# A change to a kernel

A Trainium2 kernel in raw Bass. Each change is traced through the code before it is run; then its result is given, and at the end why.

## The inputs

From the reference program:

~~~python
D_MODEL = 1024
BATCH = 1
SEQ = 512
DEPTH = 1
BLOCK = 128
WINDOW = 128
H_A = 8
KV_A = 2
G_A = H_A // KV_A
DH_A = 64
H_B = 4
DH_B = 64
N_BUCKETS = 32
MAX_EXACT = N_BUCKETS // 2
REL_MAX_DIST = 128
N_BIAS_HEADS = H_A + H_B
N_EXPERTS = 32
TOP_K = 4
D_FF = D_MODEL
SWIGLU_ALPHA = 1.702
SWIGLU_LIMIT = 7.0
MOE_BLOCK = 128
NORM_EPS = 1e-6
SUBLN_EPS = 1e-5
QA_W = H_A * DH_A
KA_W = KV_A * DH_A
VA_W = KV_A * DH_A
QB_W = H_B * 2 * DH_B
KB_W = H_B * 2 * DH_B
VB_W = H_B * 2 * DH_B
SPLIT_SIZES = (QA_W, KA_W, VA_W, QB_W, KB_W, VB_W, D_MODEL, D_MODEL)
IN_W = QA_W + KA_W + VA_W + QB_W + KB_W + VB_W + 2 * D_MODEL
MIX_W = QA_W + H_B * 2 * DH_B
kernel_name = "hybrid_swa_sink_diffattn_moe_block"
_drawn_inputs = setup_inputs
def setup_inputs(seed: int = 0) -> dict:
    key = jax.random.key(seed)
    ks = jax.random.split(key, 22)
    nrm = jax.random.normal
    f32 = jnp.float32
    L, D, E, F = DEPTH, D_MODEL, N_EXPERTS, D_FF
    return {
        "x": nrm(ks[0], (BATCH, SEQ, D), f32),
        "c": nrm(ks[1], (BATCH, D), f32),
        "rel_bias_table": 0.2 * nrm(ks[2], (N_BUCKETS, N_BIAS_HEADS), f32),
        "w_ada": 0.5 * D ** -0.5 * nrm(ks[3], (L, D, 6 * D), f32),
        "b_ada": 0.01 * nrm(ks[4], (L, 6 * D), f32),
        "g_mix_pre": 1.0 + 0.05 * nrm(ks[5], (L, D), f32),
        "g_mix_post": 1.0 + 0.05 * nrm(ks[6], (L, D), f32),
        "g_ffn_pre": 1.0 + 0.05 * nrm(ks[7], (L, D), f32),
        "g_ffn_post": 1.0 + 0.05 * nrm(ks[8], (L, D), f32),
        "w_in": D ** -0.5 * nrm(ks[9], (L, D, IN_W), f32),
        "w_out": MIX_W ** -0.5 * nrm(ks[10], (L, MIX_W, D), f32),
        "attn_sinks": nrm(ks[11], (L, H_A), f32),
        "diff_lambda": 0.1 * nrm(ks[12], (L, 4, DH_B), f32),
        "diff_subln_g": 1.0 + 0.05 * nrm(ks[13], (L, 2 * DH_B), f32),
        "w_router": D ** -0.5 * nrm(ks[14], (L, D, E), f32),
        "b_router": 0.01 * nrm(ks[15], (L, E), f32),
        "w_gate_up": D ** -0.5 * nrm(ks[16], (L, E, D, 2 * F), f32),
        "b_gate_up": 0.01 * nrm(ks[17], (L, E, 2 * F), f32),
        "w_down": F ** -0.5 * nrm(ks[18], (L, E, F, D), f32),
        "b_down": 0.01 * nrm(ks[19], (L, E, D), f32),
    }
def setup_inputs(seed=0):
    import zlib
    import numpy as np
    out = dict(_drawn_inputs(seed))
    spreads = {}
    factors = {'g_ffn_post': 4.284,
     'attn_sinks': 6.561,
     'b_router': 3.691,
     'b_gate_up': 8.0,
     'b_down': 8.0}
    for name, (base, spread) in spreads.items():
        noise = np.random.default_rng([zlib.crc32(name.encode()), seed]).standard_normal(out[name].shape)
        drawn = base * np.exp(spread * noise) if base else spread * noise
        out[name] = __import__('jax').numpy.asarray(drawn.astype(out[name].dtype))
    for name, factor in factors.items():
        out[name] = (out[name] * factor).astype(out[name].dtype)
    return out
~~~

## The kernel

This version passes the check below. Parts that the changes do not touch are left out, as marked.

~~~python
import math
from contextlib import ExitStack
import numpy as np
import concourse.bass as bass
from concourse import mybir
F32 = mybir.dt.float32
F32R = mybir.dt.float32r
BF16 = mybir.dt.bfloat16
I32 = mybir.dt.int32
U32 = mybir.dt.uint32
ALU = mybir.AluOpType
ACT = mybir.ActivationFunctionType
AX_X = mybir.AxisListType.X
P = 128
D = 1024
KC = D // P
T = 512
TC = T // P
# ... lines 19 to 21 left out
N_BUCKETS, MAX_EXACT, REL_MAX = 32, 16, 128
E = 32
TOPK = 4
FF = D
ALPHA, LIMIT = 1.702, 7.0
EPS, EPS_SUB = 1e-6, 1e-5
# ... lines 28 to 34 stand in the diff
IN_FLIGHT, AHEAD = 4, 3
HALVES, SPL = 12, 4
MORE = 15
GATE_MAX = LIMIT / (1.0 + math.exp(-ALPHA * LIMIT))
REL = 2 * P + P
# ... lines 40 to 46 left out
def constants():
    ident = np.eye(P, dtype=np.float32)
    upper = np.triu(np.ones((P, P), np.float32), 1)
    dist = 255 - np.arange(REL)
    hot = (bucket(dist)[None, :] == np.arange(N_BUCKETS)[:, None])
    near = (dist >= 0) & (dist < P)
    causal = dist >= 0
    oh = np.zeros((N_BUCKETS + 1, 2, REL), np.float32)
    oh[:N_BUCKETS, 0], oh[N_BUCKETS, 0] = hot * near, ~near
    oh[:N_BUCKETS, 1], oh[N_BUCKETS, 1] = hot * causal, ~causal
    sel = np.tile(np.eye(E, E + 1, dtype=np.float32), (3, 1))
    pick = np.concatenate([np.eye(E, E + 2, 1, dtype=np.float32), np.triu(np.ones((E, E + 2), np.float32), 2)], 1)
# ... lines 59 to 66 stand in the diff
    with ctx:
        program(nc, ctx, x, c, rel_bias_table, w_ada, b_ada, g_mix_pre, g_mix_post, g_ffn_pre, g_ffn_post, w_in,
                w_out, attn_sinks, diff_lambda, diff_subln_g, w_router, b_router, w_gate_up, b_gate_up, w_down,
# ... lines 70 to 78 stand in the diff
    wide_d = dram("bias_vectors_repeated", (H_A + H_B, P, REL), F32)
# ... lines 80 to 86 stand in the diff
        return nc.alloc_sbuf_tensor_at(name, shape, dt, offset=base + off)
    raw = at("raw", [P, 4, HK, UN], F32, 0)
    whf = at("whf", [P, 2, HK, UN], F32R, 32 * KB)
# ... lines 90 to 92 left out
    s_sb = [at(f"s_sb{b}", [P, 1024], F32, off * KB) for b, off in enumerate((0, 4, 36, 40))]
    pt = at("pt", [P, 2, 1024], F32, 8 * KB)
    ota = at("ota", [P, H_A // 2, T], F32, 16 * KB)
# ... lines 96 to 102 stand in the diff
    x1s = at("x1s", [P, 2, D], F32, 36 * KB)
    h2s = at("h2s", [P, 2, D], F32, 44 * KB)
    h2t = at("h2t", [P, KC, P], F32, 52 * KB)
    junk = at("junk", [P, D], F32, 56 * KB)
    wr = at("wr", [P, KC, E], F32, 60 * KB)
# ... lines 108 to 118 stand in the diff
    ht = at("ht", [P, KC, T], F32, 124 * KB)
    hx = at("hx", [P, 2, D], F32, 144 * KB)
    mrow = at("mrow", [1, 4, UN], F32, 96 * KB)
# ... lines 122 to 130 left out
    oh = at("oh", [N_BUCKETS + 1, 2 * REL], F32, 178 * KB)
# ... lines 132 to 137 left out
    gpf = at("gpf", [P, D], F32, 201 * KB)
    grow3 = at("grow3", [P, D], F32, 44 * KB)
    xh = at("xh", [P, KC, P], F32R, 128 * KB)
    xl = at("xl", [P, KC, P], F32R, 132 * KB)
    ah = at("ah", [P, KC, P], F32R, 136 * KB)
    al = at("al", [P, KC, P], F32R, 140 * KB)
    actv = at("actv", [P, D], F32, 144 * KB)
# ... lines 145 to 151 stand in the diff
        t = at(name, shape, dt, small_at[0])
        small_at[0] += -(-n // 32) * 32
        assert base + small_at[0] <= 229344
# ... lines 155 to 163 stand in the diff
    nhalf = small("nhalf", [P, H_B], F32)
    cact = small("cact", [P, KC], F32)
    sinkb = small("sinkb", [P, H_A], F32)
# ... lines 167 to 174 left out
    rs1 = small("rs1", [P, 3, TC], F32)
# ... lines 176 to 182 left out
    NMX, MX, DSK, ESK, SUM, DEN, FAC = range(7)
    sn = at("sn", [P, 3, H_B], F32, 35 * KB + 512)
    r_at = [166 * KB]
    def route(name, shape, dt):
        n = int(np.prod(shape[1:])) * (2 if dt == BF16 else 4)
        t = at(name, shape, dt, r_at[0])
        r_at[0] += -(-n // 32) * 32
        assert r_at[0] <= 175 * KB
        return t
    lg = route("lg", [P, TC, E], F32)
    mv = route("mv", [P, TC, 8], F32)
    mi = route("mi", [P, TC, 8], U32)
    ef = route("ef", [P, TC, TOPK], F32)
    hot = route("hot", [P, TC, TOPK, E], F32)
    hotr = route("hotr", [P, TC, TOPK, E], F32)
    mask = route("mask", [P, TC, E], BF16)
# ... lines 199 to 210 stand in the diff
    wsum = route("wsum", [P, 2, TC], F32)
    self_ = route("self", [96, E + 1], F32)
# ... lines 213 to 216 left out
    ps = ctx.enter_context(nc.psum_tensor("ps", [P, 8, UN], F32))
    def sem(name):
        return ctx.enter_context(nc.semaphore(name))
    bmods_in = sem("bmods_in")
    c_in, x_in, gpre_in, small_in, bada_in = map(sem, ("c_in", "x_in", "gpre_in", "small_in", "bada_in"))
    oh_in, biasv_out, wide_out, toep_in, wo_in, ball_in, grow_in = map(
        sem, ("oh_in", "biasv_out", "wide_out", "toep_in", "wo_in", "ball_in", "grow_in"))
    raw_in = [sem(f"raw_in{s}") for s in range(4)]
    pool_set, one_set, csig_ready, cact_ready, ada_step, raw_used = map(
        sem, ("pool_set", "one_set", "csig_ready", "cact_ready", "ada_step", "raw_used"))
# ... lines 227 to 238 left out
    sig_gates, ya_ps, yb_ps, y1_ready, y2_ready, y_ready, yss_ready, yrs_step, yg_ready, x1_ready = map(
# ... lines 240 to 244 left out
    xr_in = [sem("xr_in0"), sem("xr_in1")]
    route_in, slot_init, route_step, rank_ps, dest_ready, slot_out, slot_in = map(
        sem, ("route_in", "slot_init", "route_step", "rank_ps", "dest_ready", "slot_out", "slot_in"))
    over_ready, nk_ps, nk_ready, wdiff_ready, wexp_ready = map(
        sem, ("over_ready", "nk_ps", "nk_ready", "wdiff_ready", "wexp_ready"))
# ... lines 250 to 255 stand in the diff
        return ap.rearrange("p a b -> p (a b)")
# ... lines 257 to 264 left out
        return bass.AP(tensor=src.tensor, offset=src.offset, ap=[[0, P], [1, n]])
    def total(count, i):
        return sum(count(u) for u in UNITS[:i + 1])
# ... lines 268 to 366 left out
    def attention_dve(dve):
# ... lines 368 to 400 left out
        def after(i):
# ... lines 402 to 419 left out
            nc.vector.scalar_tensor_tensor(dst[:, 0, :], dst[:, 1, :], st[:, w, DEN, 0:1], dst[:, 0, :], ALU.mult,
# ... lines 421 to 427 stand in the diff
                nc.vector.tensor_copy(bparts[:], ball[:]).then_inc(bias_step, 1)
                return
            cut, lo = ((False, 1), (False, 2), (True, 1), (True, 2), (False, 2), (True, 2))[n - 1]
            rows = slice(32 * lo, 32 * lo + 32)
# ... lines 432 to 461 left out
    def attention_act(act):
        def exps(i):
# ... lines 464 to 467 left out
            for m in range(dst.shape[1]):
                nc.scalar.activation(dst[:, m, :], dst[:, m, :], ACT.Exp, bias=st[:, w, NMX, m:m + 1],
                                     accum_out=st[:, w, SUM, m:m + 1]).then_inc(exp_ready, 1)
# ... lines 471 to 510 left out
    def merge_pe(pe):
# ... lines 512 to 559 left out
        pe.wait_ge(lg_ready, TC)
# ... lines 561 to 568 stand in the diff
        for t in range(TC):
            nc.scalar.activation(nat[:, t, UN:], nat[:, t, UN:], ACT.Sigmoid).then_inc(sig_gates, 1)
# ... lines 571 to 576 left out
        for t in range(TC):
# ... lines 578 to 580 left out
            square(x1s[:, t % 2, :], rs1[:, 0, t:t + 1])
            act.wait_ge(h2t_ps, t + 1)
# ... lines 583 to 594 stand in the diff
            dve.wait_ge(route_step, masks_done(t) - 2)
            nc.vector.tensor_tensor(hot[:, t, :, :], experts[:].unsqueeze(1).to_broadcast([P, TOPK, E]),
                                    ef[:, t, :].unsqueeze(2).to_broadcast([P, TOPK, E]), ALU.is_equal).then_inc(route_step, 1)
            dve.wait_ge(route_step, masks_done(t) - 1)
# ... lines 599 to 605 stand in the diff
                                    ALU.mult).then_inc(dest_step, 1)
            dve.wait_ge(dest_step, 2 * t + 1)
            nc.vector.tensor_reduce(rsel[:, TOPK * t:TOPK * (t + 1)], hotr[:, t, :, :], AX_X, ALU.add).then_inc(dest_step, 1)
# ... lines 609 to 614 stand in the diff
        nc.vector.tensor_copy(sel[:], self_[:]).then_inc(route_step, 1)
        dve.wait_ge(route_step, 3)
        for t in range(TC):
# ... lines 618 to 649 left out
            nc.vector.tensor_tensor(h2s[:, w, :], y1[:, w, :], shf[:], ALU.add).then_inc(h2_ready, 1)
# ... lines 651 to 653 left out
            nc.vector.tensor_tensor(lg[:, t, :], ps[:, 6, 0:E], brow[:], ALU.add).then_inc(lg_ready, 1)
# ... lines 655 to 662 stand in the diff
                                    ALU.is_gt).then_inc(over_ready, 1)
        dve.wait_ge(over_ready, NB - 1)
# ... lines 665 to 678 stand in the diff
        dve.wait_ge(nk_ready, 1)
        nc.vector.tensor_tensor(past[:], ends.unsqueeze(1).to_broadcast([1, MORE + 1, E]),
                                j_of.unsqueeze(2).to_broadcast([1, MORE + 1, E]), ALU.is_le).then_inc(plan_step, 1)
        dve.wait_ge(plan_step, 1)
        nc.vector.tensor_reduce(plan[:, 0, :], past[:], AX_X, ALU.add).then_inc(plan_step, 1)
# ... lines 684 to 702 left out
    def merge_pool(pool, power):
# ... lines 704 to 706 left out
        pool.dma_start(upperf[:], upper_c).then_inc(route_in, 16)
        pool.dma_start(experts[:], iota_c).then_inc(route_in, 16)
# ... lines 709 to 721 stand in the diff
        pool.wait_ge(slot_init, 16)
        for t in range(TC):
            power(rs[:, 2, t:t + 1], rs[:, 1, t:t + 1], yrs_step, 2 * t + 1)
            power(rs1[:, 2, t:t + 1], rs1[:, 1, t:t + 1], x1rs_step, 2 * t + 1)
# ... lines 726 to 731 stand in the diff
        sp.wait_ge(t_ps, len(UNITS))
# ... lines 733 to 748 left out
    half_used, wh_done, wl_done = map(sem, ("half_used", "wh_done", "wl_done"))
    rawm_in = raw_in + [sem(f"rawm_in{s}") for s in range(4, HALVES)]
# ... lines 751 to 757 stand in the diff
    def is_first(p):
        return isinstance(p, int) and p == 0
    def used(p, v):
        return N_D + v + 1 if is_first(p) else p * HALVES + (v + 1)
# ... lines 762 to 776 left out
    def planned_expert(eng, p):
        return eng.value_load(ptab[0:1, 0, bass.ds(p - (E - 2), 1)], min_val=0, max_val=E - 1)
    def planned_column(eng, p):
        return eng.value_load(ptab[0:1, 1, bass.ds(p - (E - 2), 1)], min_val=0, max_val=NB * (E + 2) - 1)
# ... lines 781 to 784 left out
    def further_passes(eng, count, body, j=0, d=E - 1):
# ... lines 786 to 791 left out
    def experts_sync(sp):
        sp.wait_ge(h2_ready, TC)
        load_half(sp, 0, gate_up_half(0, 0))
        load_half(sp, 1, gate_up_half(0, 1))
        sp.wait_ge(h2t_ps, TC)
        for w in range(2):
            sp.wait_ge(x1_out[w], 32)
            sp.wait_ge(h2_out[w], 32)
        def body(p, e, d):
            if is_first(p):
                for v in range(UP, N_GU):
                    if v == 6:
                        sp.wait_ge(lg_ps, TC)
                    load_half(sp, v, gate_up_half(e, v))
                for v in range(N_D):
                    load_half(sp, DOWN + v, down_half(e, v))
                return
            for v in range(N_GU):
                sp.wait_ge(half_used, used(p - 1, v))
                sp.sem_inc(passed, 1)
                load_half(sp, v, gate_up_half(e, v))
            if not (isinstance(p, int) and p == 1):
                for v in range(N_D):
                    sp.wait_ge(half_used, used(p - 1, DOWN + v))
                    sp.sem_inc(passed, 1)
                    load_half(sp, DOWN + v, down_half(d, v))
        first_passes(sp, body)
        count = further_blocks(sp)
        further_passes(sp, count, body)
        last = planned_expert(sp, count + (E - 1))
        for v in range(N_D):
# ... lines 823 to 828 stand in the diff
                ins = nc.tensor.transpose(TURNED[:, k // 4, (k % 4) * P:(k % 4 + 1) * P], src[:, k * P:(k + 1) * P], ident[:])
            ins.then_inc(done, 1)
# ... lines 831 to 839 left out
        def biased(banks, e, column):
# ... lines 841 to 854 stand in the diff
            if not is_first(p):
# ... lines 856 to 867 stand in the diff
                pe.wait_ge(nk_ready, 1)
# ... lines 869 to 891 stand in the diff
            if not first:
                act.wait_ge(half_used, used(p, v) - SPL)
            nc.scalar.activation(flat(wh[v % SPL][:]), flat(rawm[v][:]), ACT.Copy).then_inc(wh_done, 1)
# ... lines 895 to 909 left out
        def acts_high(p):
            act.wait_ge(at_done, p + 1)
            nc.scalar.activation(flat(ah[:]), flat(TURNED), ACT.Copy).then_inc(ah_done, 1)
        def outputs(p, halves_used, first=False):
# ... lines 914 to 924 stand in the diff
                if v == N_GU - 1:
                    gate(p)
                    tokens_high(p + 1)
            if not is_first(p):
                outputs(p - 1, used(p, HALVES - 1), first=isinstance(p, int) and p == 1)
            acts_high(p)
        first_passes(act, body)
# ... lines 932 to 937 stand in the diff
            nc.vector.tensor_tensor(flat(wl[v][:]), flat(rawm[v][:]), flat(wh[v % SPL][:]),
                                    ALU.subtract).then_inc(wl_done, 1)
# ... lines 940 to 946 left out
        def tokens_low(p):
            dve.wait_ge(xh_done, p + 1)
            nc.vector.tensor_tensor(flat(xl[:]), flat(TURNED), flat(xh[:]), ALU.subtract).then_inc(xl_done, 1)
        def acts_low(p):
# ... lines 951 to 957 stand in the diff
        def product(p):
            dve.wait_ge(u_ready, p + 1)
            dve.wait_ge(g_ready, p + 1)
            nc.vector.scalar_tensor_tensor(actv[:], actv[:], GATE_MAX, upv[:], ALU.min, ALU.mult).then_inc(act_ready, 1)
# ... lines 962 to 968 stand in the diff
                if v == 1 and not is_first(p):
# ... lines 970 to 980 left out
# ... lines 981 to 1078 stand in the diff
        def load(slot, g, src, n=UN):
            if not isinstance(g, int) or g >= 4:
                sp.wait_ge(raw_used, g - 3)
            sp.dma_start(raw[:, slot, :, 0:n], src).then_inc(raw_in[slot], 16)
# ... lines 1083 to 1103 left out
        for k in range(2):
# ... lines 1105 to 1112 stand in the diff
        act.dma_start(bmods[:], b_ada[0:1, 0:4 * UN]).then_inc(bmods_in, 16)
# ... lines 1114 to 1133 left out
        def split_high(m, slot, m_slot, arrivals, n=UN):
# ... lines 1135 to 1151 left out
        def unit(u, dst, last=False):
# ... lines 1153 to 1176 left out
    def _(pe):
# ... lines 1178 to 1247 left out
        def unit(u, transposed):
            for h in range(2):
                pe.wait_ge(raw_used, (10 if h == 0 else 12) + 4 * u)
                for q in range(4):
                    if h == 0:
                        pe.wait_ge(evac_done, 5 + 4 * u + q)
                    for k in range(HK):
                        kk = HK * h + k
# ... lines 1256 to 1279 left out
            spread(j, j - 4, latemod_ps if j % 2 else None)
# ... lines 1281 to 1287 stand in the diff
        nc.vector.memset(one[:], 1.0).then_inc(one_set, 1)
        nc.vector.memset(nhalf[:], -0.5).then_inc(one_set, 1)
        nc.vector.memset(tabx[N_BUCKETS:N_BUCKETS + 1, :], MASKED).then_inc(tab_ready, 1)
# ... lines 1291 to 1324 left out
        def split_low(m, slot, m_slot, n=UN):
# ... lines 1326 to 1351 left out
        def unit(u, last=False):
# ... lines 1353 to 1363 left out
        nc.vector.tensor_tensor(halves(gpm[:]), ps[:, 4:6, :], halves(grow1[:]), ALU.mult).then_inc(latemod_ready, 1)
        unit(N_W - 1, last=True)
        dve.wait_ge(latemod_ps, 3)
        nc.vector.scalar_tensor_tensor(halves(gf[:]), ps[:, 4:6, :], 1.0, halves(grow2[:]), ALU.add,
# ... lines 1368 to 1375 stand in the diff
        pool.dma_start(ident[:], ident_c).then_inc(small_in, 16)
        pool.dma_start(tabx[0:N_BUCKETS, :], rel_bias_table).then_inc(small_in, 16)
# ... lines 1378 to 1387 left out
        def power(dst, src, done, n):
            pool.wait_ge(done, n)
            nc.gpsimd.tensor_tensor(dst, src, nhalf[:, 0:src.shape[1]], ALU.pow).then_inc(done, 1)
# ... lines 1391 to 1401 left out
        pool.dma_start(wide_d, bass.AP(tensor=bias_d.tensor, offset=bias_d.offset,
                                       ap=[[REL, H_A + H_B], [0, P], [1, REL]])).then_inc(wide_out, 16)
# ... lines 1404 to 1411 left out
        pool.dma_start(toep[:, H_A:H_A + H_B, :], shifted(H_A, 1, H_B)).then_inc(toep_in, 16)
# ... lines 1413 to 1424 stand in the diff
def kernel(**inputs):
# ... lines 1426 to 1439 left out
~~~

## The check

Each version is built for the chip and then run in the instruction-level simulator with its race detector on. The run must end, and the outputs must be finite and agree with the reference within bounds. A version can fail by a data race, a semaphore race, a deadlock, NaN or inf, wrong values, a read of memory that it has not written, or a refusal by the build. The simulator fills memory that was never written with NaN and refuses most reads of bytes that still belong to an earlier tile. The race detector takes semaphore waits and drains, with what follows from them, as order. Queue order serves between TensorE's matmuls and transposes, except in the row-tile case below; on another engine it does not order a compute instruction's write after an earlier compute instruction's read, whatever the distance. It also counts as data races, when nothing orders them, two engines on one PSUM bank and 32-partition quadrant, reads included; two matmuls from different row tiles of one tiling mode into one bank and quadrant; and two Pool instructions in which different Q7 cores both read or both write the same 16 partitions, the cores being counted from each operand's start partition. A wait on an engine's compute instruction covers its earlier compute instructions. Most reads of SBUF or PSUM bytes last written under another tensor's name are refused, padding included.

## Change 1, to the kernel above

~~~diff
--- before.py
+++ after.py
@@ -28,7 +28,6 @@
 LAM_INIT = 0.8 - 0.6 * math.exp(0.0)
 QK_SCALE = DH ** -0.5
 MASKED = -1e30
-PAD_ROW = 1 << 20
 UN = 512
 HK = KC // 2
 NB = T // P
@@ -59,8 +58,11 @@
     iota_e = np.tile(np.arange(E, dtype=np.float32), (P, 1))
     tok = np.arange(TC)[None, :, None] * P + np.arange(P)[:, None, None]
     rows = (tok * TOPK + np.arange(TOPK)[None, None, :]).reshape(P, TC * TOPK).astype(np.int32)
-    rows = np.stack([rows // TOPK, rows], 2)
-    return ident, upper, oh.reshape(N_BUCKETS + 1, 2 * REL), sel, pick, iota_e, rows
+    rows = np.stack([rows // TOPK, 0 * rows], 2).astype(np.int32)
+    spare = np.stack([T + np.arange(T * E) // E % P, np.zeros(T * E)], 1).astype(np.int32)
+    unused = np.tile(np.stack([T + np.arange(P), np.zeros(P)], 1)[:, None, :], (1, NB * (E + 2), 1)).astype(np.int32)
+    tokens = np.tile(np.arange(T, dtype=np.float32), (P, 1))
+    return ident, upper, oh.reshape(N_BUCKETS + 1, 2 * REL), sel, pick, iota_e, rows, spare, unused, tokens
 def build(nc, x, c, rel_bias_table, w_ada, b_ada, g_mix_pre, g_mix_post, g_ffn_pre, g_ffn_post, w_in, w_out,
           attn_sinks, diff_lambda, diff_subln_g, w_router, b_router, w_gate_up, b_gate_up, w_down, b_down, out):
     ctx = ExitStack()
@@ -70,9 +72,9 @@
                 b_down, out)
 def program(nc, ctx, x, c, rel_bias_table, w_ada, b_ada, g_mix_pre, g_mix_post, g_ffn_pre, g_ffn_post, w_in, w_out,
             attn_sinks, diff_lambda, diff_subln_g, w_router, b_router, w_gate_up, b_gate_up, w_down, b_down, out):
-    ident_c, upper_c, oh_c, sel_c, pick_c, iota_c, rows_c = [
+    ident_c, upper_c, oh_c, sel_c, pick_c, iota_c, rows_c, spare_c, unused_c, tokens_c = [
         nc.inline_tensor(a, name=f"const_{n}").ap() for a, n in
-        zip(constants(), ("ident", "upper", "buckets", "sel", "pick", "experts", "rows"))]
+        zip(constants(), ("ident", "upper", "buckets", "sel", "pick", "experts", "rows", "spare_slots", "unused_slots", "tokens"))]
     def dram(name, shape, dt):
         return nc.dram_tensor(name, shape, dt, kind="Internal").ap()
     bias_d = dram("bias_vectors", (H_A + H_B, REL), F32)
@@ -80,7 +82,7 @@
     x1_d = dram("x_after_mixing", (T, D), F32)
     h2_d = dram("h_ffn", (T, D), F32)
     slot_d = dram("slot_rows", (T * E, 2), I32)
-    y_d = dram("expert_rows", (T * TOPK, D), F32)
+    sum_d = dram("expert_sums", (T + P, D), F32)
     base = 16512
     KB = 1024
     def at(name, shape, dt, off):
@@ -96,7 +98,7 @@
     otb = at("otb", [P, H_B, T], F32, 24 * KB)
     on = at("on", [P, H_B, P], F32, 32 * KB)
     osq = at("osq", [P, P], F32, 34 * KB)
-    ball = at("ball", [96, 3 * D], F32, 52 * KB)
+    ball = at("ball", [96, 2 * D], F32, 52 * KB)
     wo = at("wo", [P, KC, D], F32, 64 * KB)
     y1 = at("y1", [P, 2, D], F32, 0)
     y2 = at("y2", [P, 2, D], F32, 8 * KB)
@@ -108,11 +110,12 @@
     rawm = [at(f"rawm{s}", [P, 2, D], F32, 8 * s * KB) for s in range(HALVES)]
     wl = [at(f"wl{s}", [P, 2, D], F32R, 8 * s * KB) for s in range(HALVES)]
     wh = [at(f"wh{s}", [P, 2, D], F32R, (96 + 8 * s) * KB) for s in range(SPL)]
-    yt = at("yt", [P, 2, TOPK, D], F32, 0)
-    x1e = at("x1e", [P, 2, D], F32, 32 * KB)
-    yo = at("yo", [P, 2, D], F32, 40 * KB)
-    fin = at("fin", [P, 2, D], F32, 48 * KB)
-    junke = at("junke", [P, D], F32, 56 * KB)
+    sums = at("sums", [P, TC, D], F32, 32 * KB)
+    x1e = at("x1e", [P, TC, D], F32, 48 * KB)
+    yo = at("yo", [P, TC, D], F32, 64 * KB)
+    junke = at("junke", [P, D], F32, 80 * KB)
+    place = at("place", [P, T], F32, 189 * KB)
+    tokens = at("tokens", [P, T], F32, 191 * KB)
     qk = at("qk", [P, 12, T], F32, 96 * KB)
     ka2 = at("ka2", [P, KV_A, T], F32, 120 * KB)
     nat = at("nat", [P, TC, 5 * UN], F32, 124 * KB)
@@ -145,7 +148,10 @@
     upv = at("upv", [P, D], F32, 148 * KB)
     yb = at("yb", [P, D], F32, 152 * KB)
     xb = at("xb", [P, D], F32, 175 * KB)
-    bparts = at("bparts", [96, 3 * D], BF16, 180 * KB)
+    bparts = at("bparts", [96, 2 * D], BF16, 180 * KB)
+    bdn = at("bdn", [E, D], F32, 184 * KB)
+    hotT = at("hotT", [E, T], F32, 193 * KB)
+    inits = at("inits", [P, TC, D], F32, 136 * KB)
     small_at = [205 * KB]
     def small(name, shape, dt):
         n = int(np.prod(shape[1:])) * (2 if dt == BF16 else 4)
@@ -155,9 +161,10 @@
         return t
     ident = small("ident", [P, P], F32)
     stab = small("stab", [P, NB * (E + 2), 2], I32)
-    topw = small("topw", [P, TC * TOPK], F32)
+    stabf = stab[:].bitcast(F32)
     sel = small("sel", [96, E + 1], BF16)
     icur = small("icur", [P, 2], I32)
+    tokf = small("tokf", [P, 1], F32)
     ptab = small("ptab", [1, 2, MORE + 3], I32)
     ntab = small("ntab", [1, 1], I32)
     one = small("one", [P, 1], F32)
@@ -199,12 +206,13 @@
     rsel = route("rsel", [P, TC * TOPK], F32)
     dest = route("dest", [P, TC * TOPK], I32)
     rows = route("rows", [P, TC * TOPK, 2], I32)
+    rowsf = rows[:].bitcast(F32)
+    hotw = route("hotw", [P, TC, E], F32)
     experts = route("experts", [P, E], F32)
     brow = route("brow", [P, E], F32)
     upperf = route("upperf", [P, P], F32)
     upper = route("upper", [P, P], BF16)
     onesb = route("onesb", [P, P], BF16)
-    padt = route("padt", [P, 2 * P], I32)
     pick = route("pick", [E, 2 * (E + 2)], F32)
     over = route("over", [E, 4], F32)
     wexp = route("wexp", [P, TC, TOPK], F32)
@@ -250,6 +258,10 @@
     y_out, plan_step, plan_ready = map(sem, ("y_out", "plan_step", "plan_ready"))
     junk_step, top_step, dest_step, wsum_step = map(sem, ("junk_step", "top_step", "dest_step", "wsum_step"))
     bias_step = sem("bias_step")
+    weight_ready, hotw_ready, hotT_ps, hotT_ready, init_ps, init_ready, sum_init, stab_init, bdn_in, spare_init = map(
+        sem, ("weight_ready", "hotw_ready", "hotT_ps", "hotT_ready", "init_ps", "init_ready", "sum_init", "stab_init",
+              "bdn_in", "spare_init"))
+    hotw_step = sem("hotw_step")
     def halves(ap):
         return ap.rearrange("p (a b) -> p a b", a=2)
     def flat(ap):
@@ -421,7 +433,7 @@
                                            ALU.add).then_inc(p_ready, 1)
         def bias_parts(n):
             if n == 0:
-                dve.wait_ge(ball_in, 16 * 6)
+                dve.wait_ge(ball_in, 16 * 3)
                 dve.wait_ge(latemod_ready, 3)
                 nc.vector.tensor_scalar(ball[:, D:2 * D], ball[:, D:2 * D], 1.0, None, ALU.add).then_inc(bias_step, 1)
                 dve.wait_ge(bias_step, 1)
@@ -561,8 +573,23 @@
         for t in range(TC):
             ins = nc.tensor.matmul(ps[0:E, 6, 0:1], mask[:, t, :], onesb[:, 0:1], start=(t == 0), stop=(t == TC - 1))
         ins.then_inc(rank_ps, 1)
+        pe.wait_ge(hotw_ready, TC)
+        for t in range(TC):
+            ins = nc.tensor.transpose(ps[0:E, 4, t * P:(t + 1) * P], hotw[:, t, :], ident[:])
+        ins.then_inc(hotT_ps, 1)
         pe.wait_ge(over_ready, 4)
         nc.tensor.matmul(ps[0:1, 5, 0:2 * (E + 2)], over[:, 3:4], pick[:], start=True, stop=True).then_inc(nk_ps, 1)
+    def sums_begun_pe(pe):
+        pe.wait_ge(hotT_ready, 1)
+        pe.wait_ge(bdn_in, 16)
+        pe.wait_ge(y2_ready, TC)
+        for t in range(TC):
+            if t >= 2:
+                pe.wait_ge(init_ready, t - 1)
+            for n in range(2):
+                ins = nc.tensor.matmul(ps[:, 2 * (t % 2) + n, :], hotT[:, t * P:(t + 1) * P], bdn[:, n * UN:(n + 1) * UN],
+                                       start=True, stop=True)
+            ins.then_inc(init_ps, 1)
     def masks_done(t):
         return 3 + 3 * (t + 1)
     def merge_act(act):
@@ -583,12 +610,22 @@
             if t:
                 act.wait_ge(lg_ps, t)
             nc.scalar.activation(flat(h2t[:]), flat(ps[:, 4:6, :]), ACT.Copy).then_inc(h2t_ready, 1)
-        act.wait_ge(wdiff_ready, 1)
-        nc.scalar.activation(wexp[:], wexp[:], ACT.Exp).then_inc(wexp_ready, 1)
+            act.wait_ge(wdiff_ready, t + 1)
+            nc.scalar.activation(wexp[:, t, :], wexp[:, t, :], ACT.Exp, accum_out=wsum[:, 0, t:t + 1]).then_inc(wexp_ready, 1)
+        act.wait_ge(hotT_ps, 1)
+        nc.scalar.activation(hotT[:], ps[0:E, 4, :], ACT.Copy).then_inc(hotT_ready, 1)
+    def sums_begun_act(act):
+        for t in range(TC):
+            act.wait_ge(init_ps, t + 1)
+            nc.scalar.activation(inits[:, t, :], flat(ps[:, 2 * (t % 2):2 * (t % 2) + 2, :]), ACT.Copy).then_inc(init_ready, 1)
+        act.wait_ge(init_ready, TC)
+        act.dma_start(sum_d[0:T, :].rearrange("(t p) d -> p t d", p=P), inits[:]).then_inc(sum_init, 16)
     def merge_dve(dve):
         def chosen(t):
             nc.vector.max(mv[:, t, :], lg[:, t, :]).then_inc(top_step, 1)
             dve.wait_ge(top_step, 2 * t + 1)
+            nc.vector.tensor_tensor(wexp[:, t, :], mv[:, t, 0:TOPK], mv[:, t, 0:1].to_broadcast([P, TOPK]),
+                                    ALU.subtract).then_inc(wdiff_ready, 1)
             nc.vector.max_index(mi[:, t, :], mv[:, t, :], lg[:, t, :]).then_inc(top_step, 1)
             dve.wait_ge(top_step, 2 * t + 2)
             nc.vector.tensor_copy(ef[:, t, :], mi[:, t, 0:TOPK]).then_inc(route_step, 1)
@@ -599,7 +636,23 @@
             with nc.allow_low_precision(reason="sums of 0 and 1 that are 0 or 1"):
                 nc.vector.tensor_reduce(mask[:, t, :], hot[:, t, :, :].rearrange("p j e -> p e j"), AX_X,
                                         ALU.add).then_inc(route_step, 1)
+        def weighted(t):
+            dve.wait_ge(wexp_ready, t + 1)
+            nc.vector.reciprocal(wsum[:, 1, t:t + 1], wsum[:, 0, t:t + 1]).then_inc(wsum_step, 1)
+            dve.wait_ge(wsum_step, t + 1)
+            nc.vector.tensor_scalar(rowsf[:, TOPK * t:TOPK * (t + 1), 1], wexp[:, t, :], wsum[:, 1, t:t + 1], None,
+                                    ALU.mult).then_inc(weight_ready, 1)
+        def hot_weighted(t):
+            dve.wait_ge(weight_ready, t + 1)
+            dve.wait_ge(dest_step, 2 * t + 2)
+            nc.vector.tensor_tensor(hotr[:, t, :, :], hot[:, t, :, :],
+                                    rowsf[:, TOPK * t:TOPK * (t + 1), 1:2].to_broadcast([P, TOPK, E]),
+                                    ALU.mult).then_inc(hotw_step, 1)
+            dve.wait_ge(hotw_step, t + 1)
+            nc.vector.tensor_reduce(hotw[:, t, :], hotr[:, t, :, :].rearrange("p j e -> p e j"), AX_X,
+                                    ALU.add).then_inc(hotw_ready, 1)
         def dests(t):
+            weighted(t)
             dve.wait_ge(rank_ps, t + 1)
             nc.vector.tensor_tensor(hotr[:, t, :, :], hot[:, t, :, :],
                                     ps[:, 7, t * E:(t + 1) * E].unsqueeze(1).to_broadcast([P, TOPK, E]),
@@ -609,6 +662,7 @@
             dve.wait_ge(dest_step, 2 * t + 2)
             nc.vector.scalar_tensor_tensor(dest[:, TOPK * t:TOPK * (t + 1)], rsel[:, TOPK * t:TOPK * (t + 1)], float(E),
                                            ef[:, t, :], ALU.mult, ALU.add).then_inc(dest_ready, 1)
+            hot_weighted(t)
         dve.wait_ge(route_in, 16 * N_ROUTE)
         nc.vector.tensor_copy(upper[:], upperf[:]).then_inc(route_step, 1)
         nc.vector.memset(onesb[:], 1.0).then_inc(route_step, 1)
@@ -655,8 +709,6 @@
             dve.wait_ge(lg_ready, t + 1)
             chosen(t)
         dests(TC - 1)
-        nc.vector.tensor_tensor(wexp[:], mv[:, :, 0:TOPK], mv[:, :, 0:1].to_broadcast([P, TC, TOPK]),
-                                ALU.subtract).then_inc(wdiff_ready, 1)
         dve.wait_ge(rank_ps, TC + 1)
         for b in range(NB - 1):
             nc.vector.tensor_scalar(over[:, b:b + 1], ps[0:E, 6, 0:1], (b + 1) * P + 0.5, None,
@@ -665,14 +717,6 @@
         nc.vector.tensor_reduce(over[:, 3:4], over[:, 0:3], AX_X, ALU.add).then_inc(over_ready, 1)
         dve.wait_ge(nk_ps, 1)
         nc.vector.tensor_copy(nkf[:], ps[0:1, 5, 0:2 * (E + 2)]).then_inc(nk_ready, 1)
-    def weights_dve(dve):
-        dve.wait_ge(wexp_ready, 1)
-        nc.vector.tensor_reduce(wsum[:, 0, :], wexp[:], AX_X, ALU.add).then_inc(wsum_step, 1)
-        dve.wait_ge(wsum_step, 1)
-        nc.vector.reciprocal(wsum[:, 1, :], wsum[:, 0, :]).then_inc(wsum_step, 1)
-        dve.wait_ge(wsum_step, 2)
-        nc.vector.tensor_tensor(topw[:].rearrange("p (t j) -> p t j", t=TC), wexp[:],
-                                wsum[:, 1, :].unsqueeze(2).to_broadcast([P, TC, TOPK]), ALU.mult).then_inc(wsum_step, 1)
     def plan_dve(dve):
         more, ends = nkf[:, 1:E + 1], nkf[:, E + 4:2 * E + 4]
         j_of = experts[0:1, 0:MORE + 1]
@@ -709,13 +753,16 @@
         pool.dma_start(rows[:], rows_c).then_inc(route_in, 16)
         pool.dma_start(pick[:], pick_c).then_inc(route_in, 16)
         pool.dma_start(self_[:], sel_c).then_inc(route_in, 16)
-        nc.gpsimd.memset(padt[:], PAD_ROW).then_inc(pool_set, 1)
-        nc.gpsimd.memset(stab[:], PAD_ROW).then_inc(pool_set, 1)
+        pool.dma_start(slot_d.rearrange("(p a) b -> p (a b)", p=P),
+                       spare_c.rearrange("(p a) b -> p (a b)", p=P)).then_inc(slot_init, 16)
+        pool.dma_start(stab[:], unused_c).then_inc(stab_init, 16)
+        pool.dma_start(bdn[:], b_down[0]).then_inc(bdn_in, 16)
         nc.gpsimd.memset(xb[:], 0.0).then_inc(pool_set, 1)
-        pool.wait_ge(pool_set, 4)
-        pool.dma_start(slot_d.rearrange("(p a) b -> p (a b)", p=P), padt[:]).then_inc(slot_init, 16)
+        pool.wait_ge(pool_set, 2)
+        pool.dma_start(sum_d[T:T + P, :], xb[:]).then_inc(spare_init, 16)
         def dispatched(t):
             pool.wait_ge(dest_ready, t + 1)
+            pool.wait_ge(weight_ready, t + 1)
             for i in range(TOPK * t, TOPK * (t + 1)):
                 pool.indirect_dma_start(out=slot_d, out_offset=bass.IndirectOffsetOnAxis(ap=dest[:, i:i + 1], axis=0),
                                         in_=rows[:, i, :], in_offset=None).then_inc(slot_out, 16)
@@ -726,6 +773,7 @@
             if t:
                 dispatched(t - 1)
         dispatched(TC - 1)
+        pool.wait_ge(stab_init, 16)
         pool.wait_ge(slot_out, 16 * TC * TOPK)
         pool.dma_start(stab[:].rearrange("p (b e) a -> p b (e a)", b=NB)[:, :, 2:2 * E + 2], slot_d.rearrange("(b p e) a -> p b (e a)", b=NB, p=P)).then_inc(slot_in, 16)
     def merge_sync(sp):
@@ -751,7 +799,7 @@
     xg_in, xt_done, xh_done, xl_done, gcur, scur = map(sem, ("xg_in", "xt_done", "xh_done", "xl_done", "gcur", "scur"))
     g_ready, u_ready, act_ready, at_done, ah_done, al_done, y_copied = map(
         sem, ("g_ready", "u_ready", "act_ready", "at_done", "ah_done", "al_done", "y_copied"))
-    passed = sem("passed")
+    passed, tokens_in, scur_last = sem("passed"), sem("tokens_in"), sem("scur_last")
     N_GU, N_D = 8, 4
     UP, DOWN = 4, HALVES - N_D
     TURNED, GATED, UPPED, DOWNED = ps[:, 6:8, :], ps[:, 0:2, :], ps[:, 2:4, :], ps[:, 4:6, :]
@@ -823,6 +871,7 @@
             sp.wait_ge(half_used, used(count + (E - 1), v))
             sp.sem_inc(passed, 1)
             load_half(sp, v, down_half(last, v))
+        return count
     def experts_pe(pe):
         def transposed(src, done):
             for k in range(KC):
@@ -841,14 +890,14 @@
             for n in range(2):
                 nc.tensor.matmul(banks[:, n, :], sel[:, bass.ds(e, 1)].to_broadcast([96, P]),
                                  bparts[:, column + UN * n:column + UN * (n + 1)], start=True, stop=False)
-        def multiplied(banks, p, v, slot, a_h, a_l):
+        def multiplied(banks, p, v, slot, a_h, a_l, begins):
             pe.wait_ge(wl_done, used(p, v))
             for k in range(2):
                 kk = 2 * (v % 4) + k
-                for left, right in ((a_h, wh[slot % SPL]), (a_h, wl[slot]), (a_l, wh[slot % SPL])):
+                for i, (left, right) in enumerate(((a_h, wh[slot % SPL]), (a_h, wl[slot]), (a_l, wh[slot % SPL]))):
                     for n in range(2):
                         ins = nc.tensor.matmul(banks[:, n, :], left[:, kk, :], right[:, k, n * UN:(n + 1) * UN],
-                                               start=False, stop=kk == KC - 1 and left is a_l)
+                                               start=begins and kk == 0 and i == 0, stop=kk == KC - 1 and i == 2)
             ins.then_inc(half_used, 1)
         def body(p, e, d):
             pe.wait_ge(xl_done, p + 1)
@@ -856,12 +905,12 @@
                 pe.wait_ge(u_ready, p)
             biased(UPPED, e, D)
             for v in range(UP):
-                multiplied(UPPED, p, v, v, xh, xl)
+                multiplied(UPPED, p, v, v, xh, xl, False)
             if not is_first(p):
                 pe.wait_ge(g_ready, p)
             biased(GATED, e, 0)
             for v in range(UP, N_GU):
-                multiplied(GATED, p, v, v, xh, xl)
+                multiplied(GATED, p, v, v, xh, xl, False)
             tokens_transposed(p + 1)
             if is_first(p):
                 acts_transposed(p)
@@ -869,23 +918,23 @@
                 return
             if not (isinstance(p, int) and p == 1):
                 pe.wait_ge(y_copied, p - 1)
-            biased(DOWNED, d, 2 * D)
             for v in range(DOWN, HALVES):
                 if v == HALVES - 1:
                     acts_transposed(p)
-                multiplied(DOWNED, p, v, v, ah, al)
+                multiplied(DOWNED, p, v, v, ah, al, True)
         pe.wait_ge(dest_step, 2 * TC)
         pe.wait_ge(over_ready, 4)
+        sums_begun_pe(pe)
         tokens_transposed(0)
+        pe.wait_ge(init_ready, TC)
         first_passes(pe, body)
         count = further_blocks(pe)
         further_passes(pe, count, body)
-        last = planned_expert(pe, count + (E - 1))
         pe.wait_ge(al_done, count + E)
         pe.wait_ge(y_copied, count + (E - 1))
-        biased(DOWNED, last, 2 * D)
         for v in range(N_D):
-            multiplied(DOWNED, count + E, v, v, ah, al)
+            multiplied(DOWNED, count + E, v, v, ah, al, True)
+        return count
     def experts_act(act):
         def split_high(p, v, first=False):
             act.wait_ge(rawm_in[v], arrivals(p, v))
@@ -914,11 +963,14 @@
             act.wait_ge(half_used, halves_used)
             if not first:
                 act.wait_ge(y_out, p * 16)
-            nc.scalar.activation(yb[:], flat(DOWNED), ACT.Copy).then_inc(y_copied, 1)
+            column = p + 1 if isinstance(p, int) and p < E else planned_column(act, p)
+            nc.scalar.activation(yb[:], flat(DOWNED), ACT.Identity, scale=stabf[:, bass.ds(column, 1), 1]).then_inc(y_copied, 1)
         act.wait_ge(lg_ps, TC)
+        sums_begun_act(act)
         for v in range(SPL):
             split_high(0, v, first=True)
         tokens_high(0)
+        act.wait_ge(sum_init, 16)
         def body(p, e, d):
             for v in range(N_GU if is_first(p) else HALVES):
                 split_ahead(p, v)
@@ -932,6 +984,7 @@
         count = further_blocks(act)
         further_passes(act, count, body)
         outputs(count + (E - 1), used(count + E, N_D - 1))
+        return count
     def experts_dve(dve):
         def split_low(p, v):
             dve.wait_ge(wh_done, used(p, v))
@@ -951,7 +1004,9 @@
             dve.wait_ge(ah_done, p + 1)
             nc.vector.tensor_tensor(flat(al[:]), flat(TURNED), flat(ah[:]), ALU.subtract).then_inc(al_done, 1)
         def up(p):
-            if not is_first(p):
+            if is_first(p):
+                dve.wait_ge(sum_init, 16)
+            else:
                 dve.wait_ge(act_ready, p)
             dve.wait_ge(half_used, used(p, UP - 1))
             nc.vector.tensor_scalar(upv[:], flat(UPPED), 1.0 + LIMIT, 1.0 - LIMIT, ALU.min, ALU.max).then_inc(u_ready, 1)
@@ -962,7 +1017,6 @@
         for v in range(SPL):
             split_low(0, v)
         tokens_low(0)
-        weights_dve(dve)
         plan_dve(dve)
         def body(p, e, d):
             for v in range(N_GU if is_first(p) else HALVES):
@@ -981,98 +1035,112 @@
         count = further_blocks(dve)
         further_passes(dve, count, body)
         acts_low(count + (E - 1))
+        return count
     def experts_pool(pool):
-        def column(place, n, table_column, done):
+        def column(n, p, done, count):
+            if isinstance(p, int) and p < E:
+                return stab[:, p + 1, 0:1]
+            table_column = planned_column(pool, p)
+            nc.gpsimd.tensor_copy(icur[:, n:n + 1], stab[:, bass.ds(table_column, 1), 0]).then_inc(done, 1)
+            pool.wait_ge(done, count)
             pool.sem_inc(passed, 1)
-            nc.gpsimd.tensor_copy(icur[:, place:place + 1], stab[:, bass.ds(table_column, 1), place]).then_inc(done, 1)
-            pool.wait_ge(done, n)
-            pool.sem_inc(passed, 1)
-        def gather(p, table_column):
+            return icur[:, n:n + 1]
+        def gather(p):
             if not is_first(p):
                 pool.wait_ge(xt_done, p)
-            column(0, p + 1, table_column, gcur)
+                pool.sem_inc(passed, 1)
             pool.indirect_dma_start(out=xb[:], out_offset=None, in_=h2_d,
-                                    in_offset=bass.IndirectOffsetOnAxis(ap=icur[:, 0:1], axis=0),
+                                    in_offset=bass.IndirectOffsetOnAxis(ap=column(0, p, gcur, p - (E - 1)), axis=0),
                                     bounds_check=T - 1, oob_is_err=False).then_inc(xg_in, 16)
-        def scatter(p, table_column):
+        def scatter(p, done=scur):
             pool.wait_ge(y_copied, p + 1)
+            pool.sem_inc(passed, 1)
             if not is_first(p):
                 pool.wait_ge(y_out, p * 16)
-            column(1, p + 1, table_column, scur)
-            pool.indirect_dma_start(out=y_d, out_offset=bass.IndirectOffsetOnAxis(ap=icur[:, 1:2], axis=0),
-                                    in_=yb[:], in_offset=None, bounds_check=T * TOPK - 1,
-                                    oob_is_err=False).then_inc(y_out, 16)
+                pool.sem_inc(passed, 1)
+            pool.indirect_dma_start(out=sum_d, out_offset=bass.IndirectOffsetOnAxis(ap=column(1, p, done, p - (E - 1) if done is scur else 1), axis=0),
+                                    in_=yb[:], in_offset=None, bounds_check=T + P - 1, oob_is_err=True,
+                                    compute_op=ALU.add).then_inc(y_out, 16)
         pool.wait_ge(slot_in, 16)
         for w in range(2):
             pool.wait_ge(h2_out[w], 32)
+        pool.wait_ge(spare_init, 16)
         for p in range(3):
-            gather(p, p + 1)
+            gather(p)
+        pool.dma_start(tokens[:], tokens_c).then_inc(tokens_in, 16)
+        pool.wait_ge(sum_init, 16)
         for p in range(3, E):
-            scatter(p - 3, p - 2)
-            gather(p, p + 1)
+            scatter(p - 3)
+            gather(p)
         count = further_blocks(pool)
-        scatter(E - 3, E - 2)
-        gather(E, planned_column(pool, E))
+        scatter(E - 3)
+        gather(E)
         def body(p, e, d):
-            scatter(p - 2, planned_column(pool, p - 2))
-            gather(p + 1, planned_column(pool, p + 1))
+            scatter(p - 2)
+            gather(p + 1)
         further_passes(pool, count, body)
-        for p in (count + (E - 2), count + (E - 1)):
-            scatter(p, planned_column(pool, p))
-        return count
-    fin_out = [sem("fin_out0"), sem("fin_out1")]
-    yt_in = [sem("yt_in0"), sem("yt_in1")]
+        scatter(count + (E - 2), scur_last)
+    tokf_ready, place_ready, last_ps, sums_in, x1e_in, fin_out = map(
+        sem, ("tokf_ready", "place_ready", "last_ps", "sums_in", "x1e_in", "fin_out"))
     comb_step, fsq_ready, frs_step, fg_ready, fin_ready = map(
         sem, ("comb_step", "fsq_ready", "frs_step", "fg_ready", "fin_ready"))
-    def final_pool(pool, power, further):
-        pool.wait_ge(y_out, further * 16 + 16 * E)
-        pool.sem_inc(passed, 1)
-        rows_of = y_d.rearrange("(t p j) d -> t p j d", p=P, j=TOPK)
-        for t in range(TC):
-            w = t % 2
-            if t >= 2:
-                pool.wait_ge(fin_ready, t - 1)
-            pool.dma_start(yt[:, w, :, :], rows_of[t]).then_inc(yt_in[w], 16)
-            pool.dma_start(x1e[:, w, :], x1_d[t * P:(t + 1) * P, :]).then_inc(yt_in[w], 16)
-            if t:
-                power(rs1[:, 2, t - 1:t], rs1[:, 1, t - 1:t], frs_step, 2 * t - 1)
-        power(rs1[:, 2, TC - 1:TC], rs1[:, 1, TC - 1:TC], frs_step, 2 * TC - 1)
-    def final_dve(dve):
-        for t in range(TC):
-            w = t % 2
-            dve.wait_ge(yt_in[w], 32 * (t // 2 + 1))
-            for j in range(TOPK):
-                wgt = topw[:, t * TOPK + j:t * TOPK + j + 1]
-                if j == 0:
-                    ins = nc.vector.tensor_scalar(yo[:, w, :], yt[:, w, j, :], wgt, None, ALU.mult)
-                else:
-                    dve.wait_ge(comb_step, t * TOPK + j)
-                    ins = nc.vector.scalar_tensor_tensor(yo[:, w, :], yt[:, w, j, :], wgt, yo[:, w, :], ALU.mult, ALU.add)
-                ins.then_inc(comb_step, 1)
+    def final_pe(pe, further):
+        pe.wait_ge(place_ready, 1)
+        pe.wait_ge(y_copied, further + E)
+        for t in range(TC):
+            for n in range(2):
+                ins = nc.tensor.matmul(ps[:, 2 * t + n, :], place[:, t * P:(t + 1) * P], yb[:, n * UN:(n + 1) * UN],
+                                       start=True, stop=True)
+            ins.then_inc(last_ps, 1)
+    def final_pool(pool, power):
+        for t in range(TC):
+            power(rs1[:, 2, t:t + 1], rs1[:, 1, t:t + 1], frs_step, 2 * t + 1)
+    def final_dve(dve, further):
+        column = planned_column(dve, further + (E - 1))
+        nc.vector.tensor_copy(tokf[:], stab[:, bass.ds(column, 1), 0]).then_inc(tokf_ready, 1)
+        dve.wait_ge(tokens_in, 16)
+        dve.wait_ge(tokf_ready, 1)
+        nc.vector.tensor_scalar(place[:], tokens[:], tokf[:, 0:1], None, ALU.is_equal).then_inc(place_ready, 1)
+        def summed(t):
+            if t == 0:
+                dve.wait_ge(sums_in, 16 * TC)
+            dve.wait_ge(last_ps, t + 1)
+            nc.vector.tensor_tensor(halves(yo[:, t, :]), ps[:, 2 * t:2 * t + 2, :], halves(sums[:, t, :]),
+                                    ALU.add).then_inc(comb_step, 1)
+        def finished(t):
             dve.wait_ge(fsq_ready, t + 1)
             nc.vector.tensor_scalar(rs1[:, 1, t:t + 1], rs1[:, 0, t:t + 1], 1.0 / D, EPS, ALU.mult,
                                     ALU.add).then_inc(frs_step, 1)
             dve.wait_ge(frs_step, 2 * t + 2)
-            dve.wait_ge(comb_step, (t + 1) * TOPK)
-            nc.vector.scalar_tensor_tensor(yo[:, w, :], yo[:, w, :], rs1[:, 2, t:t + 1], gpf[:], ALU.mult,
+            nc.vector.scalar_tensor_tensor(yo[:, t, :], yo[:, t, :], rs1[:, 2, t:t + 1], gpf[:], ALU.mult,
                                            ALU.mult).then_inc(fg_ready, 1)
             dve.wait_ge(fg_ready, t + 1)
-            if t >= 2:
-                dve.wait_ge(fin_out[w], 16)
-            nc.vector.tensor_tensor(fin[:, w, :], x1e[:, w, :], yo[:, w, :], ALU.add).then_inc(fin_ready, 1)
+            nc.vector.tensor_tensor(x1e[:, t, :], x1e[:, t, :], yo[:, t, :], ALU.add).then_inc(fin_ready, 1)
+        summed(0)
+        dve.wait_ge(x1e_in, 16)
+        for t in range(TC):
+            if t + 1 < TC:
+                summed(t + 1)
+            finished(t)
     def final_act(act):
         for t in range(TC):
-            act.wait_ge(comb_step, (t + 1) * TOPK)
+            act.wait_ge(comb_step, t + 1)
             if t:
                 act.wait_ge(fsq_ready, t)
-            nc.scalar.activation(junke[:], yo[:, t % 2, :], ACT.Square, accum_out=rs1[:, 0, t:t + 1]).then_inc(fsq_ready, 1)
-    def final_sync(sp):
-        for t in range(TC):
-            w = t % 2
+            nc.scalar.activation(junke[:], yo[:, t, :], ACT.Square, accum_out=rs1[:, 0, t:t + 1]).then_inc(fsq_ready, 1)
+    def final_sync(sp, further):
+        by_tile = lambda rows: rows.rearrange("(t p) d -> p t d", p=P)
+        sp.wait_ge(half_used, used(further + (E - 1), HALVES - 1))
+        sp.sem_inc(passed, 1)
+        sp.dma_start(x1e[:], by_tile(x1_d)).then_inc(x1e_in, 16)
+        sp.wait_ge(y_out, further * 16 + 16 * (E - 1))
+        sp.sem_inc(passed, 1)
+        for t in range(TC):
+            sp.dma_start(sums[:, t, :], sum_d[t * P:(t + 1) * P, :]).then_inc(sums_in, 16)
+        for t in range(TC):
             sp.wait_ge(fin_ready, t + 1)
-            sp.dma_start(out[0, t * P:(t + 1) * P, :], fin[:, w, :]).then_inc(fin_out[w], 16)
-        for w in range(2):
-            sp.wait_ge(fin_out[w], 32)
+            sp.dma_start(out[0, t * P:(t + 1) * P, :], x1e[:, t, :]).then_inc(fin_out, 16)
+        sp.wait_ge(fin_out, 16 * TC)
     block = ctx.enter_context(nc.Block())
     @block.sync
     def _(sp):
@@ -1105,8 +1173,8 @@
             sp.dma_start(wo[:, 4 * k:4 * k + 4, :],
                          w_out[0, 4 * k * P:4 * (k + 1) * P, :].rearrange("(k p) n -> p k n", p=P)).then_inc(wo_in, 16)
         merge_sync(sp)
-        experts_sync(sp)
-        final_sync(sp)
+        further = experts_sync(sp)
+        final_sync(sp, further)
     @block.scalar
     def _(act):
         act.dma_start(ccol[:], c[0, :].rearrange("(k p) -> p k", p=P), allow_slow_non_contiguous=True).then_inc(c_in, 16)
@@ -1281,7 +1349,8 @@
         pe.wait_ge(evac_done, 8 + 4 * N_W)
         attention_pe(pe)
         merge_pe(pe)
-        experts_pe(pe)
+        further = experts_pe(pe)
+        final_pe(pe, further)
     @block.vector
     def _(dve):
         accf = acc[:].rearrange("p a b -> p (a b)")
@@ -1368,8 +1437,8 @@
                                        ALU.mult).then_inc(latemod_ready, 1)
         attention_dve(dve)
         merge_dve(dve)
-        experts_dve(dve)
-        final_dve(dve)
+        further = experts_dve(dve)
+        final_dve(dve, further)
     @block.gpsimd
     def _(pool):
         nc.gpsimd.memset(acc[:], 0.0).then_inc(pool_set, 1)
@@ -1413,12 +1482,11 @@
         pool.wait_ge(acc_done, 5 + 4 * N_W)
         pool.dma_start(grow3[:], bcast(g_ffn_post[0], D)).then_inc(grow_in, 16)
         for b in range(3):
-            pool.dma_start(ball[32 * b:32 * b + 32, 0:2 * D], b_gate_up[0]).then_inc(ball_in, 16)
-            pool.dma_start(ball[32 * b:32 * b + 32, 2 * D:3 * D], b_down[0]).then_inc(ball_in, 16)
+            pool.dma_start(ball[32 * b:32 * b + 32, :], b_gate_up[0]).then_inc(ball_in, 16)
         attention_pool(pool, power)
         merge_pool(pool, power)
-        further = experts_pool(pool)
-        final_pool(pool, power, further)
+        experts_pool(pool)
+        final_pool(pool, power)
 _INS = ['x', 'c', 'rel_bias_table', 'w_ada', 'b_ada', 'g_mix_pre', 'g_mix_post', 'g_ffn_pre', 'g_ffn_post', 'w_in',
         'w_out', 'attn_sinks', 'diff_lambda', 'diff_subln_g', 'w_router', 'b_router', 'w_gate_up', 'b_gate_up',
         'w_down', 'b_down']
~~~

### Trace

1. The diff in order.
   - Constants: `rows` becomes (token, 0); `spare`, `unused` and `tokens` are new; PAD_ROW goes.
   - DRAM: `y_d` becomes `sum_d` (640 rows).
   - SBUF: `ball`/`bparts` shrink to 2D columns. `sums`, `x1e`, `yo`, `junke` are laid at 32–84 KiB, `bdn` at 184, `place`/`tokens` at 189/191, `hotT` at 193, `inits` at 136. `topw` and `padt` go; `tokf` and `hotw` come.
   - Semaphores: weight, hotw, hotT, init, spare and tail names are added.
   - `bias_parts` waits for 48 on `ball_in`.
   - Merge: per-tile exp, weights, hotw transposes in bank 4, bias sums in banks 0–3.
   - Experts: DOWNED starts its own groups, `yb` is scaled, and the scatter accumulates.
   - Tail: the last pass goes by one-hot matmuls; SP, PE and DVE get `further`.

2. Are scatter destinations unique within one DMA? The Trainium skill's DMA page says duplicate rows in an accumulating scatter lose additions. Slot row r·32+e takes `T + r % 128`, and the table reads rank r = 128b+p, so partition p's spare is 512+p. `unused` also gives 512+p. A token selects an expert once, so real rows are distinct. Indices end at 639, equal to `T + P - 1`. That closes it.

3. Successive accumulates must not overlap. `scatter(p)` waits `y_out` p·16: p=1 waits 16, p=31 waits 496. Initial rows come through `sum_init`, waited before scatter 0, and rows 512–639 through `spare_init`, waited before the first gather, which also protects `xb`. `pool_set` counts the `acc` memset and the `xb` memset, two, against `pool.wait_ge(pool_set, 2)`.

4. Slot words: `rowsf[..., 1]` is written by `weighted(t)` after the `route_in` wait covering the rows load. `dispatched(t)` waits `weight_ready` t+1 before its four DMAs. `stab` is first filled through `stab_init`, waited before the slot read overwrites columns 1..32 of each block. All bytes have writers; bitcast keeps the tensor name.

5. Can per-tile exp deadlock? ACT at t issues `h2t_ready`, then waits `wdiff_ready` t+1. DVE produces it in `chosen(t)` after `lg_ready` t+1, which needs PE's logits from that `h2t`. For t=0 nothing from ACT's t=1 trip is visible in the chain; the same at t=3. `weighted(t)` waits `wexp_ready` t+1, already enabled. Placement of `dests(t-1)` is in left-out lines, but its inputs come from a previous trip, PE's ranks apart.

6. `hot_weighted(t)` overwrites `hotr[:, t]` only after `dest_step` 2t+2, the reduce that reads it. It finishes at `hotw_ready` 4. PE signals the count, `rank_ps` 5, before waiting for that, then transposes, then waits `over_ready` 4. DVE's order is `dests(3)`, the `over` work, `nk_ps`. No cycle.

7. Bank 4 holds h2t earlier, released by `h2t_ready` before the logits. Four [32,128] transposes fill columns 0–511. ACT copies bank 4 while PE writes bank 5 for nk: different banks. DOWNED (4, 5) first starts in pass 1, after PE has waited `hotT_ready` and `nk_ready`.

8. Initial sums: t=0 in banks 0,1; t=1 in 2,3; t=2 waits `init_ready` 1; t=3 waits 2. PE then waits `init_ready` 4 before UPPED and GATED. The product is `hotT` (32×128) with `bdn` (32×512), giving Σ w·b_down, so dropping the bias in DOWNED is compensated. With `start=True`, by the skill's PSUM page, the has_written bits of the written bank and quadrants are cleared (not the data) and the output is overwritten, so nothing stale is added.

9. `inits` spans 136–152 KiB over `ah`, `al`, `actv`, `upv`. ACT waits `sum_init` before its body, `up(0)` waits it on DVE, and `al` follows `ah_done`. Underneath lie `ht`, `nat` and `hx`; their readers precede the logits, which precede `hotw`. `hotT` at 193 follows the same chain. The earlier occupants of 184–195 are in left-out lines. Does `bdn` at 186–188 hit a live one? Old `bparts` already took 180–186 during attention; the printed lines show no conflict.

10. Route space: 1024 bytes of `padt` leave and 512 of `hotw` arrive. Small space: 64 leave, 32 arrive.

11. DOWNED: `begins and kk == 0 and i == 0` is true at v=8 (v%4=0), and at v=0 in the tail, for both n, hence once per bank. Stop falls at kk=7, i=2. GATED and UPPED keep their bias start.

12. Could the `scur`/`gcur` counts be short? For p<32 `stab[:, p+1, 0:1]` is direct and nothing increments. p=32 waits 1, p=33 waits 2. A symbolic p below 31 would give a negative count, but `further_passes` carries `j=0`, which suggests integer recursion; its body is left out. The end scatter has `scur_last` with count 1, whatever the register. Its `icur` write follows the earlier scatter's `y_out`. `icur[:, 0]` is protected by `xt_done`.

13. ACT's scale `stabf[:, ds(column,1), 1]` is a [P,1] fp32 pointer, legal for ScalarE. Its order after `slot_in` runs through gather, PE and `half_used`. Unused slots have weight 0 and finite data, since `xb` began at zero.

14. Last pass: further+31 scatters occur, and SP waits 16·(further+31). With further=0: 496. Final `yb` waits the same count on ACT before being rewritten. `place` is token equality; rows of 512 and above match nothing, so each token gets its row added once. PE waits `y_copied` further+32; `al_done` covers banks 6,7, and the gate reads of 0,1 and the `up` reads of 2,3 came earlier.

15. `x1e` and `sums` at 32–64 KiB: SP waits the last body's final half, while the tail's down weights occupy slots 0–3, 0–32 KiB. `yo` and `junke` follow `sums_in`, hence that wait. `sums_in` is waited at its full 64, and `x1e_in` at 16.

16. Tail steps: `frs_step` goes DVE 1, Pool 2, DVE 3, Pool 4 up to 8. In-place `yo` follows `fsq_ready`, so ACT has read it. `x1e` goes out after `fin_ready`, and `fin_out` reaches 64.

17. Riskiest is the accumulating scatter; the `y_out` wait before each scatter and the distinct spare rows close it. What remains open is in unseen lines, among them the occupants of 184–195 KiB, the place of `dests(t-1)` and the `further_passes` argument. The forecast is a pass.

Verdict before the run: it passes the check (chance of passing: 80 in 100).

### Result

The version passed the check. It also gave the right result on a Trainium2 chip.

## Why change 1 passed

A near version read memory that it had not written, or went out of bounds:

~~~text
RuntimeError: Attempt to read data for sbuf tensor rows_180 (id: 137) accessed memory that's potentially conflicting with
  - rowsf_181 (line 89, 
~~~

From that version to this one:

~~~diff
--- before.py
+++ after.py
@@ -161,7 +161,6 @@
         return t
     ident = small("ident", [P, P], F32)
-    stab_at = small_at[0]
     stab = small("stab", [P, NB * (E + 2), 2], I32)
-    stabf = at("stabf", [P, NB * (E + 2), 2], F32, stab_at)
+    stabf = stab[:].bitcast(F32)
     sel = small("sel", [96, E + 1], BF16)
     icur = small("icur", [P, 2], I32)
@@ -207,7 +206,6 @@
     rsel = route("rsel", [P, TC * TOPK], F32)
     dest = route("dest", [P, TC * TOPK], I32)
-    rows_at = r_at[0]
     rows = route("rows", [P, TC * TOPK, 2], I32)
-    rowsf = at("rowsf", [P, TC * TOPK, 2], F32, rows_at)
+    rowsf = rows[:].bitcast(F32)
     hotw = route("hotw", [P, TC, E], F32)
     experts = route("experts", [P, E], F32)
@@ -261,7 +259,7 @@
     junk_step, top_step, dest_step, wsum_step = map(sem, ("junk_step", "top_step", "dest_step", "wsum_step"))
     bias_step = sem("bias_step")
-    weight_ready, hotw_ready, hotT_ps, hotT_ready, init_ps, init_ready, sum_init, stab_init, bdn_in = map(
+    weight_ready, hotw_ready, hotT_ps, hotT_ready, init_ps, init_ready, sum_init, stab_init, bdn_in, spare_init = map(
         sem, ("weight_ready", "hotw_ready", "hotT_ps", "hotT_ready", "init_ps", "init_ready", "sum_init", "stab_init",
-              "bdn_in"))
+              "bdn_in", "spare_init"))
     hotw_step = sem("hotw_step")
     def halves(ap):
@@ -762,5 +760,5 @@
         nc.gpsimd.memset(xb[:], 0.0).then_inc(pool_set, 1)
         pool.wait_ge(pool_set, 2)
-        pool.dma_start(sum_d[T:T + P, :], xb[:]).then_inc(sum_init, 16)
+        pool.dma_start(sum_d[T:T + P, :], xb[:]).then_inc(spare_init, 16)
         def dispatched(t):
             pool.wait_ge(dest_ready, t + 1)
@@ -973,5 +971,5 @@
             split_high(0, v, first=True)
         tokens_high(0)
-        act.wait_ge(sum_init, 32)
+        act.wait_ge(sum_init, 16)
         def body(p, e, d):
             for v in range(N_GU if is_first(p) else HALVES):
@@ -1008,5 +1006,5 @@
         def up(p):
             if is_first(p):
-                dve.wait_ge(sum_init, 32)
+                dve.wait_ge(sum_init, 16)
             else:
                 dve.wait_ge(act_ready, p)
@@ -1067,9 +1065,9 @@
         for w in range(2):
             pool.wait_ge(h2_out[w], 32)
-        pool.wait_ge(sum_init, 16)
+        pool.wait_ge(spare_init, 16)
         for p in range(3):
             gather(p)
         pool.dma_start(tokens[:], tokens_c).then_inc(tokens_in, 16)
-        pool.wait_ge(sum_init, 32)
+        pool.wait_ge(sum_init, 16)
         for p in range(3, E):
             scatter(p - 3)
~~~

The easiest break was the weight word in `rows` and `stab`. `weighted(t)` writes it as fp32 through `rowsf`, and the indirect DMA then reads `rows[:, i, :]` as int32. `rowsf = rows[:].bitcast(F32)` and `stabf = stab[:].bitcast(F32)` are views of one tensor, so the bytes are written and read under one name.

The near version made `rowsf` and `stabf` separate tensors with `at(...)` at the same offsets. Its message says that reading `rows_180` touched memory "potentially conflicting with" `rowsf_181`. That is the check's stated rule: most reads of SBUF or PSUM bytes last written under another tensor's name are refused. The reader is likely the slot DMA; the message does not name the instruction.

The same diff also moved the zero rows of `sum_d` from `sum_init` to `spare_init`. Previously Pool's DMA and ACT's DMA both added 16 to one semaphore, and `pool.wait_ge(sum_init, 16)` could be met by either. Now each semaphore has one producer: `spare_init` is waited before the first gather, `sum_init` before the first scatter. No run shows the shared count failing by itself (not run).

Accumulating scatters stay serial through `pool.wait_ge(y_out, p * 16)`, with distinct spare rows in each DMA.

The trace in hindsight. The forecast was right. Step 4 decided it ("bitcast keeps the tensor name"); step 3 named the separate `spare_init` wait without testing a shared count.

Step 5 guesses at "`dests(t-1)` is in left-out lines, but its inputs come from a previous trip"; no printed line contradicts it. Recounted: 496 = 16·31, spare rows 512 to 639, `sums_in` 64, `frs_step` 8 all agree.

Steps 5, 9 and 12 rested on left-out lines: the place of `dests(t-1)`, the former occupant of 184 to 188 KiB under `bdn`, and the recursion of `further_passes`. The pass settles these for the simulator on this input, and the chip run gave the right result.

To carry over. When a change writes SBUF bytes under one dtype and reads those bytes under another, check that the second name is a bitcast view and not a second tensor at that offset. When two DMAs signal one semaphore, check whether a partial wait can be met by either.
